# A change to a kernel

A Trainium2 kernel in raw Bass. Each change is traced through the code before it is run; then its result is given, and at the end why.

## The inputs

From the reference program:

~~~python
D_MODEL = 2048
BATCH = 1
SEQ = 256
DEPTH = 1
HEAD_DIM = 128
N_HEADS_TOTAL = D_MODEL // HEAD_DIM
N_HEADS_A = N_HEADS_TOTAL // 2
N_HEADS_B = N_HEADS_TOTAL - N_HEADS_A
DIFF_QK_DIM = HEAD_DIM // 2
WIDTH_A = N_HEADS_A * HEAD_DIM
WIDTH_B = N_HEADS_B * HEAD_DIM
MIX_WIDTH = WIDTH_A + WIDTH_B
IN_PROJ_WIDTH = 3 * WIDTH_A + 3 * WIDTH_B
DILATED_PATTERNS = ((128, 1), (512, 4), (2048, 16))
D_FF = -(-8 * D_MODEL // (3 * 256)) * 256
ROPE_THETA = 10000.0
RMS_EPS = 1e-6
Q_BLOCK = 128
MLSTM_HEADS = 8
MLSTM_QK_DIM = 128
MLSTM_V_DIM = 256
MLSTM_QK_WIDTH = MLSTM_HEADS * MLSTM_QK_DIM
MLSTM_V_WIDTH = MLSTM_HEADS * MLSTM_V_DIM
CHUNK = 64
CONV_WIDTH = D_MODEL
CONV_GROUPS = 16
CONV_K = 3
EPS = 1e-6
SPLIT_WIDTHS = (
    MLSTM_QK_WIDTH, MLSTM_QK_WIDTH,
    MLSTM_V_WIDTH, MLSTM_V_WIDTH, MLSTM_V_WIDTH,
    MLSTM_HEADS, MLSTM_HEADS,
    CONV_WIDTH, CONV_WIDTH, CONV_WIDTH, CONV_WIDTH,
    D_MODEL, D_MODEL,
)
IN_WIDTH = sum(SPLIT_WIDTHS)
def setup_inputs(seed=0):
    out = dict(first_inputs(seed))
    for name, value in second_inputs(seed + 1).items():
        if name != "x":
            out[name + "_2"] = value
    return out
def setup_inputs(seed=0):
    import zlib
    import numpy as np
    out = dict(_drawn_inputs(seed))
    spreads = {}
    factors = {'g_pre_attn': 3.55,
     'g_out_a': 4.558,
     'lambda_q1': 4.378,
     'lambda_k1': 8.0,
     'lambda_q2': 200.0,
     'g_subln_b': 6.363,
     'g_post_attn': 3.449,
     'g_pre_ffn': 2.77,
     'g_post_ffn': 3.972,
     'norm1_w_2': 6.491,
     'b_ada_2': 5.319,
     'headnorm_w_2': 200.0,
     'lambda_k2': 3.005}
    for name, (base, spread) in spreads.items():
        noise = np.random.default_rng([zlib.crc32(name.encode()), seed]).standard_normal(out[name].shape)
        drawn = base * np.exp(spread * noise) if base else spread * noise
        out[name] = __import__('jax').numpy.asarray(drawn.astype(out[name].dtype))
    for name, factor in factors.items():
        out[name] = (out[name] * factor).astype(out[name].dtype)
    return out
~~~

## The kernel

This version passes the check below. Parts that the changes do not touch are left out, as marked.

~~~python
import math
from collections import namedtuple
from contextlib import ExitStack
import numpy as np
import concourse.bass as bass
from concourse import mybir
F32 = mybir.dt.float32
F32R = mybir.dt.float32r
I32 = mybir.dt.int32
ALU = mybir.AluOpType
ACT = mybir.ActivationFunctionType
AX = mybir.AxisListType
RADD = bass.bass_isa.ReduceOp.add
P = 128
D = 2048
S = 256
# ... lines 17 to 24 left out
MH = 8
MV = 256
GATES_AT = 8192
CONV_AT = 8208
GAB_AT = 16400
LAMBDA_INIT = 0.8 - 0.6 * math.exp(0.0)
EPS = 1e-6
BIG = 1e30
SQUARES_BOUND = 3.4028235e38 / 256
RAWS = 4
HLS = 4
OUT_BOUND = 1.9e19
ADA_CHUNKS, ADA_OF_C, ADA_FIRST = 144, 96, 32
GATE_AT = (32, 80, 128)
MOD_AT = (48, 96)
TWO_PI_1 = 6.28125
TWO_PI_2 = float(np.float32(np.floor((2 * math.pi - TWO_PI_1) * 2 ** 21) / 2 ** 21))
TWO_PI_3 = float(np.float32(2 * math.pi - TWO_PI_1 - TWO_PI_2))
ROUND = 1.5 * 2 ** 23
Q_K, V_AT, CONV, O_AT, Z_AT, GATE_B, GATE_A, PROJ_B, PROJ_A, OUT_2 = 0, 4, 8, 24, 28, 32, 36, 40, 44, 48
GROUPS_2 = 52
HALVES_2 = 8 * GROUPS_2
EVAC = 11
SWITCHES = {PROJ_B: 0, PROJ_A: 1, OUT_2: 2}
W_IN_COLS = [3072, 4096, 3584, 4608, 5120, 5632, 0, 1024, 512, 1536, 2048, 2560]
QK_GROUPS = [0, 1, 2, 3, 6, 7, 8, 9]
V_GROUPS = [4, 5, 10, 11]
W_OUT_CHUNKS = [(0, 2), (0, 3), (1, 2), (1, 3), (2, 2), (2, 3), (1, 0), (1, 1), (2, 0), (2, 1), (0, 0), (0, 1),
                (3, 0), (3, 1), (3, 2), (3, 3)]
# ... lines 54 to 60 stand in the diff
def first_half(h):
    if h < 8 * EARLY:
        n, g = divmod(h, EARLY)
    else:
        g, n = divmod(h, 8)
    return g, n, n == 0, n == 7
def first_bank(g):
    return 2 * g if g < EARLY else 2 * (g % 2)
def is_direct(h):
    if h >= 8 * EARLY:
        return False
    g, n, *_ = first_half(h)
    return g in DIRECT and n < DIRECT_PAIRS
def qk_turn_bank(i, t):
    return 3 if i < 3 else 6 if i == 3 else first_bank(QK_GROUPS[i]) + t
SCORE_BANKS = (5, 4)
ROPE_AT = [31, 33, 35, 37, 59, 67, 75, 83]
QK_TURN_AT = [(32, 33), (34, 35), (37, 38), (39, 40), (58, 60), (66, 68), (74, 76), (82, 84)]
def qk_turn_at(h, off):
    for i, at in enumerate(QK_TURN_AT):
        if h - off in at:
            return i, at.index(h - off)
    return None
def v_at(h):
    g, r = divmod(h - EVAC, 8)
    return V_GROUPS.index(g) if r == 0 and g in V_GROUPS else None
def unit_at(h, off):
    n, r = divmod(h - UNITS_AT - off, 4)
    return n if r == 0 and 0 <= n < NH else None
# ... lines 90 to 128 left out
ROOT_OUT, ROOT_ROWS, ROOT_LAST = ((2, 4), (6, 8)), ((3, 5), (7, 9)), (10, 11)
# ... lines 130 to 138 left out
class Section:
    def __init__(self, plan, name, body, n_iter, groups=0):
# ... lines 141 to 159 left out
        self.landed0 = list(plan.landed)
        self.before = list(plan.last)
# ... lines 162 to 195 left out
def first_body():
# ... lines 197 to 206 left out
    for c in range(16, 64):
        body.append(("W", c))
        body += [("A",)] * ADA_BEHIND.count(c)
# ... lines 210 to 238 left out
def build(nc, x, c_rows, pos_cols, smalls, lambda_q1, lambda_k1, lambda_q2, lambda_k2,
# ... lines 240 to 243 left out
    with ctx:
# ... lines 245 to 249 left out
        PS = ctx.enter_context(nc.psum_tensor("PS", [P, 8, 512], F32))
# ... lines 251 to 255 left out
        X = sb("X", [P, NT, D])
# ... lines 257 to 265 left out
        SMALL = sb("SMALL", [P, 224])
        WIFH = sb("WIFH", [P, NK, 16], F32R)
        WIFL = sb("WIFL", [P, NK, 16], F32R)
        READ = sb("READ", [P, 8 * EARLY])
# ... lines 270 to 285 left out
        SQG = SMALL[:, 48:56].rearrange("p (u g) -> p u g", u=NT)
# ... lines 287 to 305 left out
        VO = region(0, NT, 2048)
# ... lines 307 to 309 left out
        JUNKD = region(8192, 1024)
# ... lines 311 to 356 left out
        SQP = SMALL[:, 170:174].rearrange("p (u n) -> p u n", u=NT)
        SQ2 = SMALL[:, 176:184].rearrange("p (u i) -> p u i", u=NT)
        names = """small_in c_in x_in x_in_1 ms_0 root_0 rstd_0 xn_0 mixc_ready c_silu c_spread cact_ready attn_in pos_in mask_in cs_done angles_done lam_ready
            ada_step gate_ready gate_out c_2_in mod_ready first_rows hi_ready lo_ready half_used group_out
            sq_done ms_ready root_ready rstd_ready rows_normed src_t xt_out pair_t pair_out xh_ready x_ready
            act_chain dve_chain qk_out v_out qk_ready
            qk_t qt_ready s_done neg_ready exp_done t_ready attn_ready r_ready pt_t pt_ready pv_done o_done oc_ready ssq_done
            head_ms head_root mix_rstd mix_ready mix_t mtb_ready part_out wo_sq wo_out y0_ready
            gg_in post_done
# ... lines 366 to 378 left out
            def link(ins):
                count[0] += 1
                ins.then_inc(which, 1)
                eng.wait_ge(which, count[0])
# ... lines 383 to 408 left out
        def _(sp):
# ... lines 410 to 413 left out
            def slot_wait(sec, it):
                freed = sec.slot_free(0, it)
                if freed is not None:
                    sp.wait_ge({"W": s.lo_ready, "D": s.hi_ready, "A": s.ada_step, "P": s.half_used}[freed[0]], freed[1])
            sp.dma_start(C_IN, c_rows[0:1, :]).then_inc(s.c_in, 16)
            sec = secs["first"]
            for it in sec.items:
                slot_wait(sec, it)
                if it["kind"] == "A":
                    ada_dma(sec, it)
                    if it["j"] == 0:
                        for u in range(NT):
                            sp.dma_start(X[:, u, :], x[0, u * P:(u + 1) * P, :]).then_inc((s.x_in, s.x_in_1)[u], 16)
# ... lines 427 to 454 left out
            for n, (u, cols) in enumerate(((0, slice(0, 1024)), (0, slice(1024, 2048)), (1, slice(0, 512)), (1, slice(512, 1280)))):
                sp.wait_ge(s.out_ready, n + 1)
                sp.dma_start(out[0, u * P:(u + 1) * P, cols], X[:, u, cols]).then_inc(s.out_done, 16)
            sp.wait_ge(s.out_done, 80)
        @block.gpsimd
        def _(pool):
# ... lines 461 to 466 left out
            pool.wait_ge(s.half_used, 26)
# ... lines 468 to 473 left out
            pool.wait_ge(s.post_done, 4)
            pool.dma_start(C_ROW_2, c_rows[1:2, :].to_broadcast([P, D])).then_inc(s.c_2_in, 16)
            gate_rows(1, GG)
            pool.wait_ge(s.post_done, 8)
# ... lines 478 to 491 left out
        def _(act):
            link = chain(act, s.act_chain)
            def hi_half(sec, i, it, hf):
# ... lines 495 to 498 left out
                if is_direct(h):
                    wait(act, s.half_used, h + 1 - 4 * EARLY // len(DIRECT))
                    act.activation(as_it_is(h), whole, ACT.Copy).then_inc(s.hi_ready, 1)
                    return
                wait(act, s.half_used, h + 1 - HLS)
                act.activation(HI[:, (it["half"] + hf) % HLS, :], whole, ACT.Copy).then_inc(s.hi_ready, steps(sec, it, hf))
            def group_evac(g):
                q, sec = g % 2, secs["ffn"]
                act.wait_ge(s.half_used, sec.half(0, 16 * (g + 1)))
# ... lines 508 to 510 left out
            def down_halves():
                sec = secs["down"]
                for it in sec.items:
# ... lines 514 to 516 left out
                    act.wait_ge(s.half_used, secs["ffn"].half(0, 160 + k + 1) if k < 4 else sec.half(0, it["half"]) - 6)
# ... lines 518 to 531 left out
            def next_junk():
                act.wait_ge(s.sq_done, squares_done[0] - 1)
                squares_done[0] += 1
                return JUNK[:, 1024 * (squares_done[0] % 2):1024 * (squares_done[0] % 2) + 1024]
            def piece_squares(u, n, done):
                act.wait_ge(s.post_done, done)
                act.activation(next_junk(), X[:, u, 1024 * n:1024 * n + 1024], ACT.Square, accum_out=SQP[:, u, n:n + 1])\
                   .then_inc(s.sq_done, 1)
            def modulate_rows(t, n, us):
# ... lines 541 to 544 left out
                if n >= 4:
                    act.wait_ge(s.x_ready, PARTS_BEFORE + turn_no(t, n - 4, 1))
                    act.wait_ge(s.half_used, secs[("ffn", "second")[t]].half(0, 2))
# ... lines 548 to 552 left out
            def turned_high(t, n, us):
                act.wait_ge(s.pair_out, turn_no(t, n, us[0]))
                act.activation(XH[:, 2 * n:2 * n + 2, positions_of(us)], modulated(n, us), ACT.Copy).then_inc(s.xh_ready, 1)
# ... lines 556 to 574 left out
            act.activation(JUNKX, X[:, 0, :], ACT.Square, accum_out=SQ[:, 0:1]).then_inc(s.sq_done, 1)
# ... lines 576 to 578 left out
            act.wait_ge(s.sq_done, 1)
            act.activation(JUNKX, X[:, 1, :], ACT.Square, accum_out=SQ[:, 1:2]).then_inc(s.sq_done, 1)
            root_of(1, 1)
            act.wait_ge(s.rstd_ready, 1)
            act.activation(XN[:, 1, :], X[:, 1, :], ACT.Copy, scale=RSTD[:, 1:2]).then_inc(s.rows_normed, 1)
# ... lines 584 to 595 left out
            def x_pair(n):
# ... lines 597 to 601 left out
                act.activation(XH[:, 2 * n:2 * n + 2, :], XT[:, 2 * n:2 * n + 2, :], ACT.Copy).then_inc(s.xh_ready, 1)
            def v_evac(i):
                g = V_GROUPS[i]
                act.wait_ge(s.half_used, 8 * g + 8)
                at = 1024 * (i < 2) + 512 * (i % 2)
                act.activation(VO[:, :, at:at + 512], PS[:, first_bank(g):first_bank(g) + 2, :], ACT.Copy).then_inc(s.v_out, 1)
# ... lines 608 to 622 left out
            def unit_out(n):
# ... lines 624 to 626 left out
                for u in range(NT):
                    m = act.activation(VO[:, u, at:at + HD], PS[:, 7, u * HD:u * HD + HD], ACT.Copy, scale=RB(n, 0)[:, u:u + 1])
# ... lines 629 to 644 left out
            def dilated_out(i):
                act.wait_ge(s.pv_done, NH + i + 1)
                act.wait_ge(s.r_ready, NH + i + 1)
                for u in range(NT):
                    m = act.activation(VO[:, u, i * HD:i * HD + HD], PS[:, 7, u * HD:u * HD + HD], ACT.Copy, scale=RA0(i)[:, u:u + 1])
# ... lines 650 to 660 left out
            def head_norm(n, slots):
                act.wait_ge(s.mix_rstd, n + 1)
                for slot in slots:
                    at = slot * HD
                    for u in range(NT):
                        v = VO[:, u, at:at + HD]
# ... lines 667 to 672 left out
            def mixb_hi(t):
                act.wait_ge(s.half_used, 88 + 4 + t + 1)
                act.wait_ge(s.mtb_ready, t + 1)
                act.activation(XH[:, 8 + 2 * t:10 + 2 * t, :], MTB[:, 2 * t:2 * t + 2, :], ACT.Copy).then_inc(s.xh_ready, 1)
            def mixa_hi(b):
                act.wait_ge(s.half_used, 88 + 2 * b + 2)
                act.wait_ge(s.mix_t, 5 + b)
                act.activation(XH[:, 4 * b:4 * b + 4, :], PS[:, 4:6, :].rearrange("p b (k t) -> p (b k) t", t=S), ACT.Copy,
                               scale=MIXC[:, 0:1]).then_inc(s.xh_ready, 1)
            def part_evac():
                act.wait_ge(s.half_used, 100)
                act.activation(PART, PS[:, 0:2, :], ACT.Copy).then_inc(s.part_out, 1)
            def out_squares(n, g, src, used, us=range(NT)):
                if g == 0:
                    act.wait_ge(s.y0_ready, 1)
                wait(act, s.wo_sq, 2 * n)
                for u in us:
                    if g == 3 and u == 0:
                        act.wait_ge(s.first_rows, 1)
                    else:
                        act.wait_ge(s.half_used, used)
                    act.activation(JUNKW[:, u, :], src[:, u, :], ACT.Square, accum_out=SQG[:, u, g:g + 1]).then_inc(s.wo_sq, 1)
            def beside_first(h):
# ... lines 696 to 738 left out
                if h == 124:
                    out_squares(2, 0, VO[:, :, 0:512], 120)
# ... lines 741 to 752 left out
                if h == 22:
                    tables()
                if h == 39:
                    lambda_exps()
                beside_first(h)
            def to_ffn():
                sec = secs["ffn"]
                out_squares(3, 3, PS[:, 0:2, :], 128, (0,))
                root_of(0, ROOT_OUT[0][0])
                piece_squares(0, 0, 1)
                piece_squares(0, 1, 2)
                root_of(0, ROOT_ROWS[0][0])
                out_squares(3, 3, PS[:, 0:2, :], 128, (1,))
                root_of(1, ROOT_OUT[0][1])
                modulate_rows(0, 0, (0,))
                first_hi(sec, 2)
                piece_squares(1, 0, 3)
                piece_squares(1, 1, 4)
                root_of(1, ROOT_ROWS[0][1])
                turned_high(0, 0, (0,))
                modulate_rows(0, 0, (1,))
                modulate_rows(0, 1, (0, 1))
                turned_high(0, 0, (1,))
                turned_high(0, 1, (0, 1))
                first_hi(sec, 3)
                modulate(0, 2, (0, 1))
            def to_second():
                sec, end = secs["second"], secs["down"].half(1, 0)
                def out_part(u, n):
# ... lines 782 to 796 stand in the diff
                turned_high(1, 0, (0,))
                turned_high(1, 1, (0,))
                piece_squares(1, 0, 7)
                piece_squares(1, 1, 8)
                root_of(1, ROOT_ROWS[1][1])
                first_hi(sec, 2)
                modulate_rows(1, 0, (1,))
                modulate_rows(1, 1, (1,))
                modulate_rows(1, 2, (0, 1))
                turned_high(1, 0, (1,))
                turned_high(1, 1, (1,))
                turned_high(1, 2, (0, 1))
                first_hi(sec, 3)
                modulate(1, 3, (0, 1))
            to_ffn()
            sec = secs["ffn"]
            for it in sec.items:
                if it["kind"] != "W":
                    continue
                g = it["what"][0]
                for hf in range(2):
                    h = it["half"] + hf
                    if h in (7, 9, 11, 13, 15):
                        modulate(0, (h - 1) // 2, (0, 1))
                    if h >= 4:
                        hi_half(sec, 0, it, hf)
                    at = h % 16
                    if g and at == 3:
                        group_evac(g - 1)
# ... lines 826 to 874 left out
            def row_squares(i, us=range(NT)):
                for u in us:
                    act.wait_ge(s.rows_2, i + 1 + u * (i == 3))
                    wait(act, s.sq_2, 2 * i + u)
                    act.activation(JUNK2, X[:, u, 512 * i:512 * i + 512], ACT.Square, accum_out=SQ2[:, u, i:i + 1])\
                       .then_inc(s.sq_2, 1)
            def split_pair_hi(g, n):
                act.wait_ge(s.half_used, sec.half(0, 8 * (g - 1) + n + 1))
                if g == PROJ_B:
                    act.wait_ge(s.conv_ready, 2 * n + 2)
                elif g == PROJ_A:
# ... lines 886 to 888 left out
                    m.then_inc(s.xh_ready, 1)
# ... lines 890 to 892 left out
                act.activation(XH[:, 2 * n:2 * n + 2, :], stationary(g, n), ACT.Copy).then_inc(s.xh_ready, 1)
# ... lines 894 to 938 left out
            v = X[:, 1, 1280:2048]
# ... lines 940 to 943 left out
        def _(pe):
# ... lines 945 to 966 left out
            def narrow_low(sec, h, n, bank, stop, us):
# ... lines 968 to 973 left out
                if 1 in us:
                    m.then_inc(s.half_used, 1)
                return m
            def narrow(sec, h, n, bank, start, stop, us=range(NT)):
                narrow_high(sec, h, n, bank, start, us)
                return narrow_low(sec, h, n, bank, stop, us)
            def narrow_direct(sec, h, n, bank, start, stop):
                pe.wait_ge(s.hi_ready, sec.half(0, h) + 1)
                for kk in range(2):
                    for u in range(NT):
                        m = pe.matmul(PS[:, bank + u, :], XT[:, 2 * n + kk, u * P:(u + 1) * P],
                                      as_it_is(h)[:, kk * 512:(kk + 1) * 512], start=start and kk == 0,
                                      stop=stop and kk == 1)
                m.then_inc(s.half_used, 1)
            def down_products():
                sec = secs["down"]
                bank = lambda hf: lambda u, cc: 4 * u + 2 * hf + cc
                for k in range(2):
                    pe.wait_ge(s.xs_lo, k + 1)
                    for hf in range(2):
                        products(sec.half(0, 2 * k + hf) + 1, 2 * k + hf, k, bank(hf), k == 0, False, (1,))
                pe.wait_ge(s.f_ready, 11)
                for k in range(2):
                    for hf in range(2):
                        products(sec.half(0, 2 * k + hf) + 1, 2 * k + hf, k, bank(hf), k == 0, False, (0,)).then_inc(s.half_used, 1)
                for it in sec.items:
                    if it["kind"] != "W" or it["what"][0] < 2:
                        continue
                    k = it["what"][0]
                    pe.wait_ge(s.xs_lo, k + 1)
# ... lines 1004 to 1016 stand in the diff
                        products(sec.half(0, h) + 1, h % HLS, k % 4, bank(hf), False, False).then_inc(s.half_used, 1)
            def turn(u, k):
                at = (k % 2) * S + u * P
                return pe.transpose(PS[:, k // 2, at:at + P], XN[:, u, k * P:(k + 1) * P], IDENT[:])
            def turn_pair(t, n, us, rows):
                pe.wait_ge(s.rows_normed, rows)
                if n >= 4:
                    pe.wait_ge(s.pair_out, turn_no(t, n - 4, 1))
                for kk in range(2):
                    for i, u in enumerate(us):
                        m = pe.transpose(turned_to(t, n, us)[:, kk, i * P:(i + 1) * P], XN[:, u, (2 * n + kk) * P:(2 * n + kk + 1) * P],
                                         IDENT[:])
                m.then_inc(s.pair_t, 1)
            def keep_busy(bank, count):
                for _ in range(count):
                    pe.transpose(PS[:, bank, 384:512], IDENT[:], IDENT[:])
            def run_warm(bank, count):
                for _ in range(count):
                    pe.matmul(PS[:, bank, 0:P], ONES_SQUARE, ONES_SQUARE, start=True, stop=True)
            pe.wait_ge(s.dve_chain, 2)
            run_warm(7, 9)
            pe.wait_ge(s.c_silu, 1)
            for n in range(2):
                for b in (2 * n, 2 * n + 1):
                    m = pe.matmul(PS[:, b, :], ONES_SQUARE, C_ROW[:, 512 * b:512 * b + 512], start=True, stop=True)
                m.then_inc(s.c_spread, 1)
            run_warm(7, 22)
            pe.wait_ge(s.small_in, 16)
# ... lines 1045 to 1088 left out
            def unit_pv(n):
# ... lines 1090 to 1094 left out
                for u in range(NT):
                    for kk in range(u + 1):
                        m = pe.matmul(PS[:, 7, u * HD:(u + 1) * HD], PT[:, 6 + n % 2, (u + kk) * P:(u + kk + 1) * P],
                                      VO[:, kk, at:at + HD], start=kk == 0, stop=kk == u, skip_group_check=True)
# ... lines 1099 to 1115 left out
            def dilated_pv(i):
# ... lines 1117 to 1121 left out
                for u in range(NT):
                    for kk in range(u + 1):
                        m = pe.matmul(PS[:, 7, u * HD:(u + 1) * HD], PT[:, i, (u + kk) * P:(u + kk + 1) * P], VO[:, kk, at:at + HD],
                                      start=kk == 0, stop=kk == u, skip_group_check=True)
                m.then_inc(s.pv_done, 1)
            def mixb_turn(t):
# ... lines 1128 to 1130 left out
                for kk in range(2):
                    at = 1024 + (2 * t + kk) * HD
                    for u in range(NT):
                        m = pe.transpose(PS[:, 4, kk * S + u * P:kk * S + (u + 1) * P], VO[:, u, at:at + HD], IDENT[:])
                m.then_inc(s.mix_t, 1)
            def mixa_turn(b):
# ... lines 1137 to 1141 left out
                for kk in range(4):
                    for u in range(NT):
                        m = pe.transpose(PS[:, 4 + kk // 2, kk % 2 * S + u * P:kk % 2 * S + (u + 1) * P],
                                         VO[:, u, (4 * b + kk) * HD:(4 * b + kk + 1) * HD], IDENT[:])
# ... lines 1146 to 1167 left out
            for h in range(sec.n_halves):
                if h < 96:
# ... lines 1170 to 1181 left out
                    if g == 0:
                        pe.wait_ge(s.xh_ready if n < DIRECT_PAIRS else s.x_ready, n + 1)
                    if h == 8 * EARLY:
                        pe.wait_ge(s.x_ready, 8)
                else:
# ... lines 1187 to 1200 left out
                    if h in (116, 120):
                        pe.wait_ge(s.wo_out, 1 if h == 116 else 2)
                if h == sec.n_halves - 4:
                    for i in range(4):
                        m = narrow(sec, h + i, n + i, bank, False, i == 3, (0,))
                    m.then_inc(s.first_rows, 1)
# ... lines 1207 to 1212 left out
            def first_half_of_ffn(h, u):
# ... lines 1214 to 1219 left out
                if u == 1:
                    m.then_inc(s.half_used, 1)
            keep_busy(7, 16)
            turn_pair(0, 0, (0,), 2)
            keep_busy(7, 16)
            pe.wait_ge(s.wo_out, 5)
# ... lines 1226 to 1233 left out
            for it in sec.items:
# ... lines 1235 to 1238 left out
                for hf in range(2):
# ... lines 1240 to 1246 left out
                    products(sec.half(0, h) + 1, h % HLS, k + hf, lambda u, cc: 4 * q + 2 * u + cc, k + hf == 0, k + hf == NK - 1)\
                        .then_inc(s.half_used, 1)
# ... lines 1249 to 1289 left out
                if h == 2:
                    turn_pair(1, 4, (0, 1), 10)
                if h < 5:
                    turn_pair(1, 3 + h, (0, 1), 10)
                if 8 <= h < 16:
                    gate_columns(h - 8)
                if h == 26:
                    row_turn()
                if (n := head_at(h, 16)) is not None:
                    m_pv(n)
                if (n := head_at(h, 4)) is not None:
                    m_score(n)
                if quarter_at(h, PROJ_A, 10) == 3:
                    pe.wait_ge(s.merged, 4)
                    last_merged_turn()
            pe.wait_ge(s.wo_out, 7)
            pe.wait_ge(s.sq_done, 8)
            keep_busy(0, 24)
            for n in range(2):
                turn_pair(1, n, (0,), 7)
            keep_busy(0, 16)
            def first_half_of_second(h, u):
                it = sec.items[0]
                pe.wait_ge(landed[it["slot"]], sec.landed(0, it))
                pe.wait_ge(s.pair_out, turn_no(1, h, u))
                for kk in range(2):
                    m = pe.matmul(PS[:, bank_of(0) + u, :], modulated(h, (u,))[:, kk, :],
                                  RAW[:, it["slot"], 1024 * h + 512 * kk:1024 * h + 512 * kk + 512], start=h + kk == 0, stop=False)
                if u == 1:
# ... lines 1319 to 1325 stand in the diff
            keep_busy(7, 4)
            for h in range(2):
                first_half_of_second(h, 1)
            turn_pair(1, 3, (0, 1), 9)
            for h in range(2, HALVES_2):
                g, n = divmod(h, 8)
                if h < 8:
                    pe.wait_ge(s.x_ready, PARTS_BEFORE + turn_no(1, h, 1))
                if n == 0 and g >= 2:
                    pe.wait_ge(s.group_out, left(g - 2))
                if g in SWITCHES:
                    pe.wait_ge(s.x_ready, PARTS_SWITCH + 8 * SWITCHES[g] + n + 1)
                if h == HALVES_2 - 4:
                    for i in range(4):
                        m = narrow(sec, h + i, n + i, bank_of(g), False, i == 3, (0,))
                    m.then_inc(s.first_rows, 1)
                narrow(sec, h, n, bank_of(g), n == 0, n == 7, (1,) if h >= HALVES_2 - 4 else range(NT))
                beside(h)
        @block.vector
        def _(dve):
            link = chain(dve, s.dve_chain)
            def split_half(sec, i, it, hf):
                h = sec.half(i, it["half"] + hf)
                if is_direct(h):
                    return
                dve.wait_ge(s.hi_ready, h + 1)
                if h and is_direct(h - 1):
                    dve.memset(READ[:, 0:1], 0.0).then_inc(s.lo_ready, h)
                slot = (it["half"] + hf) % HLS
                dve.tensor_tensor(LO[:, slot, :], RAW[:, it["slot"], hf * 1024:(hf + 1) * 1024],
                                  HI[:, slot, :].bitcast(F32), ALU.subtract).then_inc(s.lo_ready, steps(sec, it, hf))
            def ada_chunk(sec, it):
# ... lines 1358 to 1367 left out
                if a == MOD_AT[0] + 31:
                    modulation(2, 1, 14, 16, ADA_WITH_FFN + 4)
                if a == MOD_AT[1] + 31:
                    modulation(3, 2, 0, 16, MOD_AT[1] + 32)
# ... lines 1372 to 1399 left out
                if part == 15:
                    m.then_inc(s.f_t, 1)
            def down_low():
                sec = secs["down"]
                for it in sec.items:
                    if it["kind"] == "A":
                        ada_chunk(sec, it)
                        continue
                    k = it["what"][0]
                    dve.wait_ge(s.xs_hi, k + 1)
                    dve.tensor_tensor(XL[:, k % 4, :], FT[:, k, :], XH[:, k % 4, :].bitcast(F32), ALU.subtract).then_inc(s.xs_lo, 1)
                    for hf in range(2):
                        if k == 1 and hf == 1:
                            gated(10)
                        split_half(sec, 0, it, hf)
                        if (part := turned_at(secs["ffn"].n_halves + it["half"] + hf)) is not None:
                            f_turn(*part)
            def mean_square(u, parts):
                link(dve.tensor_reduce(SQ[:, u:u + 1], parts, AX.X, ALU.add))
                dve.tensor_scalar(MEANSQ[:, u:u + 1], SQ[:, u:u + 1], 1.0 / D, EPS, ALU.mult, ALU.add).then_inc(s.ms_ready, 1)
            def rstd(u, no):
                dve.wait_ge(s.root_ready, no)
                link(dve.reciprocal(RSTD[:, u:u + 1], ROOT[:, u:u + 1]))
            def normed_rows(us, cols):
                for u in us:
                    m = dve.tensor_scalar(XN[:, u, cols], X[:, u, cols], RSTD[:, u:u + 1], None, ALU.mult)
                m.then_inc(s.rows_normed, 1)
            def residual_piece(src, u, n):
# ... lines 1428 to 1437 stand in the diff
                dve.wait_ge(s.ada_step, done)
                link(dve.tensor_tensor(MOD[:, shift], MOD[:, shift], BCOL[:, shift], ALU.add))
                link(dve.tensor_tensor(MOD[:, scale], MOD[:, scale], BCOL[:, scale], ALU.add))
                dve.scalar_tensor_tensor(out=SCALE[:, first:last], in0=MOD[:, scale], scalar=1.0,
                                         in1=COL[:, 16 * n + first:16 * n + last], op0=ALU.add, op1=ALU.mult).then_inc(s.mod_ready, 1)
                dve.wait_ge(s.mod_ready, no + 8)
            def turned_low(t, n, us):
                pair, rows = slice(2 * n, 2 * n + 2), positions_of(us)
                dve.wait_ge(s.xh_ready, PARTS_BEFORE + turn_no(t, n, us[0]))
                dve.tensor_tensor(XL[:, pair, rows], modulated(n, us), XH[:, pair, rows].bitcast(F32),
                                  ALU.subtract).then_inc(s.x_ready, 1)
            def first_split(sec, h):
# ... lines 1450 to 1460 stand in the diff
                rstd(0, ROOT_ROWS[0][0])
                normed_rows((0,), slice(0, 256))
                dve.wait_ge(s.wo_sq, 8)
                mean_square(1, SQG[:, 1, :])
                out_gain(3, 3, 1)
                rstd(1, ROOT_OUT[0][1])
                dve.wait_ge(s.wo_out, 5)
                residual_piece(VO, 1, 0)
                residual_piece(VO, 1, 1)
                first_split(secs["ffn"], 2)
                dve.wait_ge(s.sq_done, 6)
                mean_square(1, SQP[:, 1, :])
                rstd(1, ROOT_ROWS[0][1])
                normed_rows((1,), slice(0, 256))
                normed_rows(range(NT), slice(256, 512))
                turned_low(0, 0, (0,))
                normed_rows(range(NT), slice(512, 1024))
                turned_low(0, 0, (1,))
                turned_low(0, 1, (0, 1))
                first_split(secs["ffn"], 3)
                normed_rows(range(NT), slice(1024, 2048))
                turned_low(0, 2, (0, 1))
            def to_second():
                def out_part(u, n):
                    cols = slice(1024 * n, 1024 * n + 1024)
# ... lines 1486 to 1518 stand in the diff
                normed_rows(range(NT), slice(512, 1024))
                first_split(secs["second"], 2)
                turned_low(1, 0, (1,))
                turned_low(1, 1, (1,))
                turned_low(1, 2, (0, 1))
                normed_rows(range(NT), slice(1024, 2048))
                first_split(secs["second"], 3)
                turned_low(1, 3, (0, 1))
            link(dve.memset(ONES[:], 1.0))
            link(dve.memset(ONES_SQUARE, 1.0))
            link(dve.memset(C_ROW, 0.0))
            link(dve.memset(GATE_COL, 0.0))
            dve.wait_ge(s.cact_ready, 1)
            sec = secs["first"]
            def first_columns():
                dve.wait_ge(s.small_in, 16)
                dve.tensor_copy(MIXC[:, 0:1], COL2[:, 16:17])
                dve.tensor_scalar(MIXC[:, 1:2], COL2[:, 17:18], 1.0 - LAMBDA_INIT, None, ALU.mult).then_inc(s.mixc_ready, 1)
            def first_rstd_0():
                dve.wait_ge(s.sq_done, 1)
                dve.tensor_scalar(MEANSQ[:, 0:1], SQ[:, 0:1], 1.0 / D, EPS, ALU.mult, ALU.add).then_inc(s.ms_0, 1)
                dve.wait_ge(s.root_0, 1)
                dve.reciprocal(RSTD[:, 0:1], ROOT[:, 0:1]).then_inc(s.rstd_0, 1)
                dve.wait_ge(s.rstd_0, 1)
                dve.tensor_scalar(XN[:, 0, :], X[:, 0, :], RSTD[:, 0:1], None, ALU.mult).then_inc(s.xn_0, 1)
            def first_rstd_1():
                dve.wait_ge(s.sq_done, 2)
                dve.tensor_scalar(MEANSQ[:, 1:2], SQ[:, 1:2], 1.0 / D, EPS, ALU.mult, ALU.add).then_inc(s.ms_ready, 1)
                dve.wait_ge(s.root_ready, 1)
# ... lines 1548 to 1582 left out
            def x_low(n):
                pair = slice(2 * n, 2 * n + 2)
                dve.wait_ge(s.xh_ready, n + 1)
                dve.tensor_tensor(XL[:, pair, :], XT[:, pair, :], XH[:, pair, :].bitcast(F32), ALU.subtract).then_inc(s.x_ready, 1)
            def mixb_low(t):
                pair = slice(8 + 2 * t, 10 + 2 * t)
                dve.wait_ge(s.xh_ready, 8 + t + 1)
                dve.tensor_tensor(XL[:, pair, :], MTB[:, 2 * t:2 * t + 2, :], XH[:, pair, :].bitcast(F32), ALU.subtract)\
                   .then_inc(s.x_ready, 1)
            def mixa_low(b):
                dve.wait_ge(s.xh_ready, 13 + b)
# ... lines 1594 to 1598 left out
            def rope(i):
# ... lines 1600 to 1604 left out
                dve.wait_ge(s.half_used, 29 + g if g < EARLY else 8 * g + 8)
# ... lines 1606 to 1649 left out
            def unit_clamp(n):
                dve.wait_ge(s.o_done, n + 1)
                wait(dve, s.ssq_done, 2 * n)
                dve.tensor_scalar(OCB, VO[:, :, 1024 + n * HD:1024 + n * HD + HD], OUT_BOUND, -OUT_BOUND,
# ... lines 1654 to 1664 left out
            def dilated_clamp(i):
# ... lines 1666 to 1668 left out
                dve.tensor_scalar(OCA[i % 4], VO[:, :, i * HD:i * HD + HD], OUT_BOUND, -OUT_BOUND, ALU.min, ALU.max)\
                   .then_inc(s.oc_ready, 1)
            def head_mean(n, slots, done):
                v, w = (t.rearrange("p (u h) -> p u h", u=NT)[:, :, slots] for t in (HROOT, HSQ))
                dve.wait_ge(s.ssq_done, done)
# ... lines 1674 to 1681 left out
            def out_gain(n, g, u=0):
# ... lines 1683 to 1685 left out
                if g == 3:
                    dve.wait_ge(s.wo_sq, 2 * n + 1 + u)
                    dve.tensor_tensor(VO[:, u, cols], PS[:, bank + u, :], GGA[:, cols], ALU.mult).then_inc(s.wo_out, 1)
                    return
                dve.wait_ge(s.wo_sq, 2 * n + 2)
                if g == 0:
                    dve.tensor_tensor(VO[:, :, cols], VO[:, :, cols], gain, ALU.mult).then_inc(s.wo_out, 1)
                else:
                    dve.tensor_tensor(VO[:, :, cols], PS[:, bank:bank + 2, :], gain, ALU.mult).then_inc(s.wo_out, 1)
            def out_first_group():
                dve.wait_ge(s.half_used, 120)
                dve.wait_ge(s.part_out, 1)
                dve.tensor_tensor(VO[:, :, 0:512], PS[:, 2:4, :], PART, ALU.add).then_inc(s.y0_ready, 1)
            def beside_first(h):
# ... lines 1700 to 1711 left out
                if (i := dilated_pv_at(h, 5)) is not None:
                    dilated_clamp(i)
                if (i := dilated_at(h, 6)) is not None:
                    dilated_factors(i)
                if (i := dilated_at(h, 4)) is not None:
                    dilated_max(i)
                if h == 83:
                    head_mean(0, slice(NH, 2 * NH), 16)
                if h == 84:
                    head_rstd(0, slice(NH, 2 * NH))
                if h == 99:
                    head_mean(1, slice(0, 4), 24)
                if h == 100:
                    head_rstd(1, slice(0, 4))
                if h == 103:
                    mixa_low(0)
                if h == 107:
                    head_mean(2, slice(4, 8), 32)
                if h == 108:
                    head_rstd(2, slice(4, 8))
                if h == 111:
                    mixa_low(1)
                if h == 116:
                    dve.wait_ge(s.gg_in, 16)
                    out_gain(0, 1)
                if h == 120:
                    out_gain(1, 2)
                if h == 123:
# ... lines 1740 to 1748 stand in the diff
                    if it["ada"] == 0:
                        first_rstd_0()
                        first_columns()
                        first_rstd_1()
                    if it["ada"] == 13:
                        angles()
                        wrapped(0.0, SIN)
                    if it["ada"] == 17:
                        wrapped(0.25, COS)
                    if it["ada"] < ADA_FIRST and it["ada"] % 4 == 3:
                        first_scale(it["ada"] // 4)
                    continue
                for hf in range(2):
                    h = it["half"] + hf
                    if h < EARLY * DIRECT_PAIRS and h % EARLY == 0 and h:
                        x_low(h // EARLY - 1)
                    if h == EARLY * DIRECT_PAIRS:
                        x_low(DIRECT_PAIRS - 1)
                    if EARLY * DIRECT_PAIRS <= h < 8 * EARLY and h % EARLY == 0:
                        x_low(h // EARLY)
                    if 96 <= h < 100:
                        mixb_low(h - 96)
                    split_half(sec, 0, it, hf)
                    beside_first(h)
            for h in range(sec.n_halves, sec.n_halves + 5):
                beside_first(h)
            to_ffn()
            sec = secs["ffn"]
# ... lines 1777 to 1908 left out
            def leave(g):
                y = PS[:, bank_of(g):bank_of(g) + 2, :]
                dve.wait_ge(s.half_used, sec.half(0, 8 * g + 8))
                if g >= OUT_2:
# ... lines 1913 to 1918 left out
                    dve.tensor_tensor(X[:, :, cols], X[:, :, cols], POST2[:, i % 2], ALU.add).then_inc(s.rows_2, 1)
# ... lines 1920 to 1948 left out
                elif g < CONV:
# ... lines 1950 to 1952 left out
                elif g < Z_AT:
                    dst = OT[:, g % 2]
                    wait(dve, s.mssq, 4 * (g - O_AT - 1))
                elif g < GATE_B:
                    dst = QK2[:, :, 512 * (g - Z_AT):512 * (g - Z_AT) + 512]
                elif g < GATE_A:
# ... lines 1959 to 1962 left out
            def scale_rows(i):
                v = X[:, :, 512 * i:512 * i + 512]
# ... lines 1965 to 1968 left out
            def split_pair_lo(g, n):
                pair = slice(2 * n, 2 * n + 2)
                dve.wait_ge(s.xh_ready, PARTS_SWITCH + 8 * SWITCHES[g] + n + 1)
# ... lines 1972 to 2005 left out
                        merge_turn(i, off)
                if (k := conv_at(h, 18)) is not None:
                    conv_taps(k)
                if (i := quarter_at(h, O_AT, 13)) is not None:
                    h_gate(i)
                if h == 8 * O_AT + 40:
                    h_mean()
                if h == 8 * O_AT + 42:
                    h_rstd()
                if (i := quarter_at(h, Z_AT, 14)) is not None:
                    ha_norm(i)
                for off in range(8):
                    if (i := quarter_at(h, Z_AT, 15 + off)) is not None:
                        ha_turn(i, off)
                if (i := quarter_at(h, OUT_2, 13)) is not None and i < 3:
                    scale_rows(i)
            for h in range(HALVES_2 + EVAC):
                g, n = divmod(h, 8)
                if g in SWITCHES:
                    split_pair_lo(g, n)
                if 4 <= h < 8:
                    turned_low(1, h, (0, 1))
                if 4 <= h < HALVES_2:
                    split_half(sec, 0, sec.items[h // 2], h % 2)
                beside(h)
            def last_rows(u):
                g, cols = GROUPS_2 - 1, slice(1536, 2048)
                v = X[:, u, cols]
# ... lines 2034 to 2040 stand in the diff
                dve.wait_ge(s.sq_2, 7 + u)
                mean_square(u, SQ2[:, u, :])
                last = dve.tensor_tensor(v, v, NORMF[:, cols], ALU.mult)
                if u:
                    last.then_inc(s.x_normf, 1)
                else:
                    link(last)
                dve.wait_ge(s.root_ready, ROOT_LAST[u])
                if u:
                    dve.reciprocal(RSTD[:, 1:2], ROOT[:, 1:2]).then_inc(s.rstd_ready, 1)
                    dve.wait_ge(s.rstd_ready, 2)
                    dve.wait_ge(s.x_normf, 4)
                else:
                    link(dve.reciprocal(RSTD[:, 0:1], ROOT[:, 0:1]))
                    dve.wait_ge(s.x_normf, 3)
                for cols in ((slice(0, 1024), slice(1024, 2048)), (slice(0, 512), slice(512, 1280)))[u]:
                    v = X[:, u, cols]
                    dve.tensor_scalar(v, v, RSTD[:, u:u + 1], None, ALU.mult).then_inc(s.out_ready, 1)
            for u in range(NT):
                last_rows(u)
_INS = ["x", "lambda_q1", "lambda_k1", "lambda_q2", "lambda_k2", "b_in_2",
        "normf_w_2"]
def laid_out(inputs):
    w = {name: np.asarray(inputs[name])[0] for name in ("w_ada", "w_ada_2", "w_in", "w_out", "w_gate", "w_up", "w_down", "w_in_2",
                                                        "w_proj_a_2", "w_proj_b_2", "w_out_2")}
    def rows(v, k, n):
        return v[k * P:(k + n) * P].reshape(n, P, -1).transpose(1, 0, 2)
    def chunks(pieces):
# ... lines 2069 to 2128 left out
def kernel(**inputs):
# ... lines 2130 to 2133 left out
    for name, a in [(n, inputs[n]) for n in _INS] + list(laid_out(inputs).items()) + list(constants().items()):
# ... lines 2135 to 2141 left out
~~~

## The check

Each version is built for the chip and then run in the instruction-level simulator with its race detector on. The run must end, and the outputs must be finite and agree with the reference within bounds. A version can fail by a data race, a semaphore race, a deadlock, NaN or inf, wrong values, a read of memory that it has not written, or a refusal by the build. The simulator fills memory that was never written with NaN and refuses most reads of bytes that still belong to an earlier tile.

## Change 1, to the kernel above

~~~diff
--- before.py
+++ after.py
@@ -54,7 +54,7 @@
 EARLY = 4
 DIRECT = (0, 1, 2, 3)
 DIRECT_PAIRS = 6
-ADA_BEHIND = list(range(20, 64))
+ADA_BEHIND = list(range(19, 63))
 ADA_ORDER = [*range(62), *range(64, 78), 62, 63, 78, 79, *range(80, 144)]
 ADA_WITH_FFN = 76
 UNITS_AT = 40
@@ -782,15 +782,17 @@
                     act.activation(next_junk(), PS[:, 4 * u + 2 * n:4 * u + 2 * n + 2, :].rearrange("p c n -> p (c n)"), ACT.Square,
                                    accum_out=SQP[:, u, n:n + 1]).then_inc(s.sq_done, 1)
                 act.wait_ge(s.first_rows, 2)
+                out_part(0, 0)
+                act.wait_ge(s.first_rows, 3)
                 out_part(0, 1)
-                act.wait_ge(s.wo_out, 6)
-                out_part(0, 0)
                 root_of(0, ROOT_OUT[1][0])
+                act.wait_ge(s.first_rows, 4)
+                out_part(1, 0)
                 piece_squares(0, 0, 5)
+                piece_squares(0, 1, 6)
                 act.wait_ge(s.half_used, end)
                 out_part(1, 1)
                 root_of(0, ROOT_ROWS[1][0])
-                out_part(1, 0)
                 modulate_rows(1, 0, (0,))
                 root_of(1, ROOT_OUT[1][1])
                 modulate_rows(1, 1, (0,))
@@ -1004,13 +1006,13 @@
                     if k == NKF - 2:
                         pe.wait_ge(s.xs_lo, NKF)
                         for u in range(NT):
-                            for n in range(4):
+                            for n in (0, 2, 1, 3):
                                 h = it["half"] + n
                                 m = products(sec.half(0, h) + 1, h % HLS, (k + n // 2) % 4, bank(n % 2), False, n >= 2, (u,))
-                                if u == 1:
-                                    m.then_inc(s.half_used, 1)
-                            if u == 0:
-                                m.then_inc(s.first_rows, 1)
+                                if (u, n) in ((0, 2), (0, 3), (1, 2)):
+                                    m.then_inc(s.first_rows, 1)
+                                elif u == 1:
+                                    m.then_inc(s.half_used, 2 if n == 1 else 1)
                         break
                     for hf in range(2):
                         h = it["half"] + hf
@@ -1319,7 +1321,7 @@
                     m.then_inc(s.half_used, 1)
             for h in range(2):
                 first_half_of_second(h, 0)
-            keep_busy(7, 16)
+            keep_busy(1, 16)
             for n in range(2):
                 turn_pair(1, n, (1,), 8)
             turn_pair(1, 2, (0, 1), 9)
@@ -1428,10 +1430,6 @@
                 cols = slice(1024 * n, 1024 * n + 1024)
                 dve.scalar_tensor_tensor(out=X[:, u, cols], in0=src[:, u, cols], scalar=RSTD[:, u:u + 1], in1=X[:, u, cols],
                                          op0=ALU.mult, op1=ALU.add).then_inc(s.post_done, 1)
-            def second_squares(u, done):
-                dve.wait_ge(s.post_done, done)
-                v = X[:, u, 1024:2048]
-                link(dve.tensor_tensor_reduce(JUNKD, v, v, 1.0, 0.0, ALU.mult, ALU.add, SQP[:, u, 1:2]))
             def modulation(no, n, first, last, done):
                 at = MOD_AT[n - 1]
                 shift, scale = slice(at + first, at + last), slice(at + 16 + first, at + 16 + last)
@@ -1450,11 +1448,15 @@
                 later = [it for it in sec.items if it["kind"] == "W"]
                 split_half(sec, 0, later[h // 2], h % 2)
             def to_ffn():
+                dve.wait_ge(s.wo_sq, 7)
+                mean_square(0, SQG[:, 0, :])
+                dve.wait_ge(s.xh_ready, 8)
+                modulation(1, 1, 0, 14, ADA_WITH_FFN)
+                rstd(0, ROOT_OUT[0][0])
+                dve.wait_ge(s.wo_out, 3)
+                residual_piece(VO, 0, 0)
                 out_gain(3, 3, 0)
-                mean_square(0, SQG[:, 0, :])
-                rstd(0, ROOT_OUT[0][0])
                 dve.wait_ge(s.wo_out, 4)
-                residual_piece(VO, 0, 0)
                 residual_piece(VO, 0, 1)
                 dve.wait_ge(s.sq_done, 4)
                 mean_square(0, SQP[:, 0, :])
@@ -1486,33 +1488,31 @@
                     dve.tensor_tensor(YG[:, u, cols], PS[:, 4 * u + 2 * n:4 * u + 2 * n + 2, :].rearrange("p c n -> p (c n)"),
                                       GG[:, cols], ALU.mult).then_inc(s.wo_out, 1)
                 dve.wait_ge(s.gg_in, 32)
-                dve.wait_ge(s.first_rows, 2)
+                dve.wait_ge(s.sq_done, 7)
                 out_part(0, 0)
-                dve.wait_ge(s.sq_done, 7)
-                out_part(0, 1)
                 dve.wait_ge(s.sq_done, 8)
                 mean_square(0, SQP[:, 0, :])
+                out_part(0, 1)
                 rstd(0, ROOT_OUT[1][0])
                 dve.wait_ge(s.wo_out, 7)
                 residual_piece(YG, 0, 0)
                 residual_piece(YG, 0, 1)
-                second_squares(0, 6)
                 dve.wait_ge(s.sq_done, 9)
+                out_part(1, 0)
+                dve.wait_ge(s.sq_done, 11)
                 mean_square(0, SQP[:, 0, :])
                 rstd(0, ROOT_ROWS[1][0])
                 normed_rows((0,), slice(0, 512))
-                dve.wait_ge(s.sq_done, 10)
+                dve.wait_ge(s.sq_done, 12)
+                mean_square(1, SQP[:, 1, :])
                 out_part(1, 1)
-                dve.wait_ge(s.sq_done, 11)
-                mean_square(1, SQP[:, 1, :])
-                out_part(1, 0)
                 rstd(1, ROOT_OUT[1][1])
                 dve.wait_ge(s.wo_out, 9)
                 residual_piece(YG, 1, 0)
                 residual_piece(YG, 1, 1)
                 turned_low(1, 0, (0,))
                 turned_low(1, 1, (0,))
-                dve.wait_ge(s.sq_done, 13)
+                dve.wait_ge(s.sq_done, 14)
                 mean_square(1, SQP[:, 1, :])
                 rstd(1, ROOT_ROWS[1][1])
                 normed_rows((1,), slice(0, 512))
@@ -1740,9 +1740,6 @@
                     out_first_group()
                 if h == 125:
                     out_gain(2, 0)
-                if h == 129:
-                    dve.wait_ge(s.xh_ready, 8)
-                    modulation(1, 1, 0, 14, ADA_WITH_FFN)
             for it in sec.items:
                 if it["kind"] == "A":
                     ada_chunk(sec, it)
@@ -2034,7 +2031,7 @@
                 if u:
                     dve.wait_ge(s.half_used, sec.half(0, HALVES_2))
                 else:
-                    dve.wait_ge(s.first_rows, 3)
+                    dve.wait_ge(s.first_rows, 5)
                 dve.tensor_tensor(POST2[:, 1, u], PS[:, bank_of(g) + u, :], GG2[:, cols], ALU.mult).then_inc(s.group_out, 1)
                 dve.wait_ge(s.group_out, left(g) + u)
                 dve.tensor_tensor(v, v, POST2[:, 1, u], ALU.add).then_inc(s.rows_2, 1)
~~~

### Trace

1. The diff in order.
   - `ADA_BEHIND` moves from 20..63 to 19..62.
   - ACT `to_second`: new order of `out_part` and `piece_squares`, new waits on `first_rows` 3 and 4, and the `wo_out` 6 wait is gone.
   - PE `down_products`: last item runs n in (0, 2, 1, 3), with new increments of `first_rows` and `half_used`.
   - PE: `keep_busy(7, 16)` becomes `keep_busy(1, 16)`.
   - DVE: `second_squares` removed.
   - DVE `to_ffn`: mean, modulation and first residual come before `out_gain(3, 3, 0)`; the modulation leaves h == 129.
   - DVE `to_second`: reordered, `sq_done` waits renumbered.
   - DVE `last_rows`: `first_rows` 3 becomes 5.

2. `ADA_BEHIND`: both ranges hold 44 numbers, all inside `range(16, 64)`. With `ADA_FIRST` = 32 the first section still has 32 + 44 = 76 chunks, equal to `ADA_WITH_FFN`. SP and DVE both walk `sec.items`, so a chunk is loaded and consumed one weight chunk earlier on both sides. The slot planning itself is left out, but its inputs keep their counts. Closed.

3. Does the moved modulation still find its data and order? `modulation(1, 1, 0, 14, 76)` waits `ada_step` 76, raised by the chunks that DVE has already gone through. The `xh_ready` 8 wait moved with it. It raises `mod_ready` to 9 and waits no + 8 = 9. The next modulation belongs to chunk 79, in a later section. Closed.

4. `to_ffn` on DVE. Groups (0,1), (1,2), (2,0) bring `wo_sq` to 6, and ACT's `out_squares(3, 3, ..., (0,))` makes it 7. So `wait_ge(s.wo_sq, 7)` covers all four columns of `SQG[:, 0, :]`. `ms_ready` goes from 1 to 2, as `ROOT_OUT[0][0]` = 2 expects; ACT's `root_of` directly follows those squares. `residual_piece(VO, 0, 0)` reads columns 0..1023, groups 0 and 1, gained by the first and third `out_gain`, so `wo_out` 3 covers them. `out_gain(3, 3, 0)` then writes columns 1536..2047 and raises 4, which is awaited before piece 1. While it reads bank 0, ACT reads X or bank 1. PE still waits for `wo_out` 5. Closed.

5. Last down item, base b = end − 4. n = 0 and 2 use `bank(0)`, n = 1 and 3 use `bank(1)`; within each bank pair the stop comes second. For u = 0: (0,2) finishes banks 0, 1 and raises `first_rows` 1→2; (0,3) finishes 2, 3 and raises 3. For u = 1: (1,0) makes `half_used` b+1; (1,2) finishes banks 4, 5 and raises `first_rows` 4; (1,1) adds 2, making b+3; (1,3) makes b+4 = end. The Trainium skill's PSUM page says matmuls complete in program order, so the +2 honestly covers half 2, done before half 1.

6. Can the new order starve or overwrite a split slot? Four consecutive halves fill the four `HLS` slots, and half b+3 asks `half_used` of only b. All four can be resident, as the old u = 0 pass also needed. The next section's half 2 asks end + 3 − 4 = end − 1, which is reached after (1,1), when (1,2) is long past. Closed.

7. ACT counts in `to_second`. Two squares in the first section and four in `to_ffn` leave `sq_done` at 6. Then out (0,0) 7, out (0,1) 8, out (1,0) 9, piece (0,0) 10, piece (0,1) 11, out (1,1) 12, piece (1,0) 13, piece (1,1) 14. DVE waits 7, 8, 9, 11, 12, 14 match these. `next_junk` advances one per call, so the extra square keeps the alternation of its two buffers.

8. Circular waits? DVE: 7, out (0,0); 8, mean giving `ms_ready` 6, out (0,1), root 6, residuals raising `post_done` 5 and 6; 9, out (1,0); 11, mean 7, rows; 12, mean 8, out (1,1), root 8, `post_done` 7 and 8. ACT needs `ms_ready` 6 before square 9, `post_done` 5 and 6 before 10 and 11, `ms_ready` 7 after 12, 8 before the second modulation, and `post_done` 7, 8 before 13, 14. Each is raised earlier. PE needs nothing from these two to reach end. DVE's `turned_low` waits on ACT's `turned_high`, which follows root 8 and PE's turns at rows 7. No cycle.

9. Do `SQP` values get overwritten early? ACT writes `SQP[:, 0, 0]` after `post_done` 5, behind the linked reduce at square 8; row 1 is rewritten after `post_done` 7, behind the linked reduce at 12. The column that `second_squares` wrote now comes from piece (0,1), covered by 11. Closed.

10. PSUM collisions. ACT reads 0-1 at `first_rows` 2 while PE works in 2-3; DVE reads 0-1 only after square 7. ACT reads 2-3 after 3, DVE after 8. ACT reads 4-5 after 4 while PE is in 6-7; DVE after 9. ACT reads 6-7 after end, DVE after 12. Every pair is ordered by bank.

11. `keep_busy(1, 16)`: bank 7 would now be exposed, since DVE's `out_part(1, 1)` follows the mean that lets ACT proceed. Bank 1's readers ended by `wo_out` 7 and `sq_done` 8, which PE awaits. Could bank 1 hold a turned pair or a live sum? `first_half_of_second` has awaited `pair_out` for pairs 0 and 1, row 0. `turned_to` and `bank_of` are left out; if bank 1 is `bank_of(0) + 1`, its first row-1 product has start set afterwards. `keep_busy(7, 4)` stays behind rows 8, after `wo_out` 9. No printed line makes a conflict.

12. Could `YG[:, 1, 0:1024]`, written after square 9 while PE still runs (1,1) and (1,3), lie over an operand? YG's placement is left out. The old code already wrote `YG[:, 0]` while PE ran all of row 1, but that does not settle row 1. ACT's `turned_high` write to XH still follows the `half_used` end wait, so that operand stays protected.

13. `first_rows`: 1 from the first section, 4 after down, 5 from the last section's row 0; `last_rows` waits 5. Closed.

14. Weighing: counts, roots and bank orders all close. The riskiest new access is ACT's read of banks 4-5 during PE's last products, closed by `(u, n) in ((0, 2), (0, 3), (1, 2))` with `wait_ge(s.first_rows, 4)`. What remains is unseen placement of YG and the turn banks. The forecast is a pass.

Verdict before the run: it passes the check (chance of passing: 85 in 100).

### Result

The version passed the check.

## Why change 1 passed

A near version failed with a data race:

~~~text
PsumBankConflict: PSUM bank conflict (core 0): PE WRITE(PS) and the earlier DVE READ(PS) both use PSUM bank 7, partitions 0-31, and nothing orders them: the earlier instruction is DVE instruction #1246 and engine PE is only synchronized with DVE instructions through #1245.
Prior Instruction I-18324 : DVE TensorTensor out=[dt.float32@R_set+3072:[[20880, 128], [1, 1024]]] in=[dt.float32@PS_set+3072:[[4096, 128], [1, 1024]], dt.float32@R_set+18048:[[20880, 128], [1, 1024]]] op=AluOpType.mult  update:S[wo_out]++1
[cut]
~~~

From that version to this one:

~~~diff
--- before.py
+++ after.py
@@ -1322,5 +1322,5 @@
             for h in range(2):
                 first_half_of_second(h, 0)
-            keep_busy(7, 16)
+            keep_busy(1, 16)
             for n in range(2):
                 turn_pair(1, n, (1,), 8)
~~~

The easiest place to break was the PE filler between the two row turns. PE reaches it after `first_half_of_second(h, 0)`, which waits `pair_out`, likely raised by ACT's `modulate_rows` (its lines are left out). ACT's second one follows `root_of(1, ROOT_OUT[1][1])`, so it waits for DVE's `mean_square(1, SQP[:, 1, :])`. Before the change, `out_part(1, 1)` stood ahead of that mean, so the same wait also covered its read of banks 6 and 7. The change puts `out_part(1, 1)` after the mean.

The near version kept `keep_busy(7, 16)`. Its message names a DVE TensorTensor reading `PS_set+3072`, 1024 wide, raising `wo_out`: that is `out_part(1, 1)`, instruction #1246. PE was synchronized only through #1245, likely the mean's final `tensor_scalar`.

`keep_busy(1, 16)` writes bank 1 instead. Its readers there, `out_part(0, 0)` on DVE and ACT, are behind PE's `wait_ge(s.wo_out, 7)` and `wait_ge(s.sq_done, 8)`. The later `keep_busy(7, 4)` is safe because `turn_pair(1, n, (1,), 8)` waits for rows normed after `out_part(1, 1)`.

The rule, engines touching one bank in the same partition quadrant must be ordered, comes from the message; the Trainium skill's PSUM page agrees.

The trace in hindsight. The forecast was right. Step 11 decided it: it said bank 7 "would now be exposed", because `out_part(1, 1)` follows the mean that releases ACT, and closed bank 1 with `wo_out` 7 and `sq_done` 8. The near version's message confirms the first half. Recounting gives `sq_done` 7 to 14, `half_used` b+4 and `first_rows` 5, as written.

Steps 2, 11 and 12 left doubts on unprinted lines: slot planning, `turned_to` and `bank_of`, and the placement of `YG`. The pass settles all of them for the simulator only; the version was not run on a chip.

To carry over. When a reorder moves a PSUM read past the instruction whose semaphore releases another engine, check every write by that engine, filler matmuls included, that relied on that semaphore to cover the read's bank.
